# A change to a kernel

A Trainium2 kernel in Tile. Each change is traced through the code before it is run; then its result is given, and at the end why.

## The inputs

From the reference program:

~~~python
D_MODEL = 1024
BATCH = 1
SEQ = 2048
DEPTH = 2
D_MIX = D_MODEL
GLA_HEADS = 4
GLA_DK = 64
GLA_DV = 128
GLA_WIDTH = GLA_HEADS * GLA_DV
GLA_KEY_WIDTH = GLA_HEADS * GLA_DK
GLA_GATE_RANK = 16
GLA_GATE_TEMP = 16.0
GLA_CHUNK = 64
MLA_HEADS = 4
MLA_NOPE = 128
MLA_ROPE = 64
MLA_QK = MLA_NOPE + MLA_ROPE
MLA_DV = 128
MLA_WIDTH = MLA_HEADS * MLA_DV
MLA_Q_RANK = 256
MLA_KV_RANK = 128
ROPE_THETA = 10000.0
Q_BLOCK = 128
EPS = 1e-6
IN_SPLITS = (GLA_KEY_WIDTH, GLA_KEY_WIDTH, GLA_WIDTH, GLA_GATE_RANK, GLA_WIDTH,
             MLA_Q_RANK, MLA_KV_RANK, MLA_ROPE, MLA_WIDTH)
D_IN = sum(IN_SPLITS)
kernel_name = "hymba_gla_mla_hybrid_trunk"
_drawn_inputs = setup_inputs
def setup_inputs(seed: int = 0) -> dict:
    key = jax.random.key(seed)
    ks = jax.random.split(key, 16)
    f32 = jnp.float32
    def w(k, shape, fan_in):
        return jax.random.normal(k, shape, f32) * (fan_in ** -0.5)
    def gain(k, shape):
        return 1.0 + 0.02 * jax.random.normal(k, shape, f32)
    x = jax.random.normal(ks[0], (BATCH, SEQ, D_MODEL), f32)
    offsets = jax.random.randint(ks[1], (BATCH, 1), 0, 1024, dtype=jnp.int32)
    positions = offsets + jnp.arange(SEQ, dtype=jnp.int32)[None, :]
    return {
        "x": x,
        "positions": positions,
        "norm_g": gain(ks[2], (DEPTH, D_MODEL)),
        "w_in": w(ks[3], (DEPTH, D_MODEL, D_IN), D_MODEL),
        "w_gla_gate_up": w(ks[4], (DEPTH, GLA_GATE_RANK, GLA_KEY_WIDTH), GLA_GATE_RANK),
        "b_gla_gate": 0.01 * jax.random.normal(ks[5], (DEPTH, GLA_KEY_WIDTH), f32),
        "gla_norm_g": gain(ks[6], (DEPTH, GLA_DV)),
        "mla_q_norm_g": gain(ks[7], (DEPTH, MLA_Q_RANK)),
        "w_uq": w(ks[8], (DEPTH, MLA_Q_RANK, MLA_HEADS * MLA_QK), MLA_Q_RANK),
        "mla_kv_norm_g": gain(ks[9], (DEPTH, MLA_KV_RANK)),
        "w_ukv": w(ks[10], (DEPTH, MLA_KV_RANK, MLA_HEADS * (MLA_NOPE + MLA_DV)), MLA_KV_RANK),
        "q_head_g": gain(ks[11], (DEPTH, MLA_QK)),
        "k_head_g": gain(ks[12], (DEPTH, MLA_QK)),
        "w_out": w(ks[13], (DEPTH, D_MIX, D_MODEL), D_MIX),
    }
def setup_inputs(seed=0):
    import zlib
    import numpy as np
    out = dict(_drawn_inputs(seed))
    spreads = {}
    factors = {'b_gla_gate': 8.0,
     'gla_norm_g': 4.583,
     'mla_q_norm_g': 8.0,
     'mla_kv_norm_g': 8.0,
     'q_head_g': 8.0,
     'k_head_g': 8.0}
    for name, (base, spread) in spreads.items():
        noise = np.random.default_rng([zlib.crc32(name.encode()), seed]).standard_normal(out[name].shape)
        drawn = base * np.exp(spread * noise) if base else spread * noise
        out[name] = __import__('jax').numpy.asarray(drawn.astype(out[name].dtype))
    for name, factor in factors.items():
        out[name] = (out[name] * factor).astype(out[name].dtype)
    return out
~~~

## The kernel

This version passes the check below. Parts that the changes do not touch are left out, as marked.

~~~python
import math
from contextlib import ExitStack
import numpy as np
import concourse.bass as bass
import concourse.tile as tile
from concourse import mybir
from concourse._compat import with_exitstack
F32 = mybir.dt.float32
F32R = mybir.dt.float32r
I32 = mybir.dt.int32
AF = mybir.ActivationFunctionType
ALU = mybir.AluOpType
AX = mybir.AxisListType
PSUM = bass.MemoryType.PSUM
DRAM = bass.MemoryType.DRAM
P = 128
S = 2048
D = 1024
NT = S // P
KT = D // P
DEPTH = 2
# ... lines 22 to 26 left out
QD = 512
NQD = S // QD
# ... lines 29 to 40 left out
def trunk(ctx: ExitStack, tc: tile.TileContext, x, xT, xt, positions, w_mi, w_qk, w_v, w_gt, w_mg, pk, w3s,
          w_uq, w_ukv, w_out, consts, out):
    nc = tc.nc
    V, A, T, G = nc.vector, nc.scalar, nc.tensor, nc.gpsimd
    def dma(o, i):
        nc.sync.dma_start(out=o, in_=i)
    cp = ctx.enter_context(tc.tile_pool(name="cp", bufs=1))
# ... lines 48 to 50 left out
    dp = ctx.enter_context(tc.tile_pool(name="dp", bufs=1, space=DRAM))
# ... lines 52 to 57 left out
    ones = cp.tile([P, 2], F32, name="ones")
    kpe = cp.tile([P, NT, 64], F32, name="kpe")
    cos = cp.tile([P, NT, 32], F32, name="cos")
    sin = cp.tile([P, NT, 32], F32, name="sin")
    nsin = cp.tile([P, NT, 32], F32, name="nsin")
    v3 = cp.tile([P, NT, 3], F32, name="v3")
# ... lines 64 to 70 stand in the diff
    def unit(shape, dt, name):
        return up.tile(shape, dt, tag="u", name=name)
    def tr(o, i):
        k = i.shape[0]
        T.transpose(o, i, ident[:k, :k])
    def mm3(o, lh, ll, rh, rl, start, stop):
        T.matmul(o, lhsT=lh, rhs=rh, start=start, stop=False)
        T.matmul(o, lhsT=lh, rhs=rl, start=False, stop=False)
        T.matmul(o, lhsT=ll, rhs=rh, start=False, stop=stop)
    def rsq(pool, v, n, y, tag, bufs=2):
        l = pool.tile([P, n], F32, tag=tag + "l", name="rl", bufs=bufs)
        A.activation(out=l, in_=v, func=AF.Ln)
        y0 = pool.tile([P, n], F32, tag=tag + "y", name="ry", bufs=bufs)
        A.activation(out=y0, in_=l, func=AF.Exp, scale=-0.5)
        q = pool.tile([P, n], F32, tag=tag + "q", name="rq", bufs=bufs)
        V.tensor_tensor(out=q, in0=y0, in1=y0, op=ALU.mult)
        V.tensor_tensor(out=q, in0=q, in1=v, op=ALU.mult)
        V.tensor_scalar(out=q, in0=q, scalar1=-0.5, scalar2=1.5, op0=ALU.mult, op1=ALU.add)
        V.tensor_tensor(out=y, in0=y0, in1=q, op=ALU.mult)
    def addeps(v):
        V.tensor_scalar(out=v, in0=v, scalar1=EPS, scalar2=None, op0=ALU.add)
    def logsig(pool, z, n, tag, bufs=2, a=None):
        if a is None:
            a = pool.tile([P, n], F32, tag=tag, name="ls_a", bufs=bufs)
        A.activation(out=a, in_=z, func=AF.Abs)
        A.activation(out=a, in_=a, func=AF.Exp, scale=-1.0)
        A.activation(out=a, in_=a, func=AF.Ln, bias=1.0)
        V.scalar_tensor_tensor(out=a, in0=z, scalar=0.0, in1=a, op0=ALU.min, op1=ALU.subtract)
# ... lines 99 to 106 left out
        V.tensor_scalar(out=m, in0=z, scalar1=r, scalar2=None, op0=ALU.mult)
        logsig(pool, m, 512, tag, a=a)
        A.activation(out=a, in_=a, func=AF.Exp)
        V.tensor_tensor(out=a, in0=m, in1=a, op=ALU.mult)
        return a
    od = [dp.tile([P, 512], F32, name=f"od{t}") for t in range(NT)]
    G.memset(ones, 1.0)
# ... lines 114 to 116 left out
    def rotary(pool, ps):
# ... lines 118 to 121 left out
        V.tensor_tensor(out=ang, in0=pos.unsqueeze(2).broadcast_to([P, NT, 32]),
                        in1=cst[:, C_IF:C_IF + 32].unsqueeze(1).broadcast_to([P, NT, 32]), op=ALU.mult)
        kk = pool.tile([P, NT, 32], F32, tag="osn", name="kk")
        magic = 1.5 * 2.0 ** 23
        V.tensor_scalar(out=kk, in0=ang, scalar1=float(np.float32(1.0 / (2 * math.pi))), scalar2=magic,
                        op0=ALU.mult, op1=ALU.add)
        V.tensor_scalar(out=kk, in0=kk, scalar1=-magic, scalar2=None, op0=ALU.add)
        rest = 2 * math.pi
        for i in range(5):
# ... lines 131 to 135 left out
            V.scalar_tensor_tensor(out=ang, in0=kk, scalar=-c, in1=ang, op0=ALU.mult, op1=ALU.add)
            rest -= c
        lim = 3.1415925
        V.tensor_scalar(out=ang, in0=ang, scalar1=lim, scalar2=-lim, op0=ALU.min, op1=ALU.max)
        V.tensor_scalar(out=kk, in0=ang, scalar1=-1.0, scalar2=None, op0=ALU.mult)
        V.tensor_tensor(out=kk, in0=ang, in1=kk, op=ALU.max)
        V.tensor_scalar(out=kk, in0=kk, scalar1=-1.0, scalar2=math.pi / 2, op0=ALU.mult, op1=ALU.add)
        A.activation(out=cos, in_=kk, func=AF.Sin)
        tc.keep_in_program_order(A.activation(out=sin, in_=ang, func=AF.Sin))
        tc.keep_in_program_order(A.preload_act_table_set("natural_log_exp_and_others"))
        V.tensor_scalar(out=nsin, in0=sin, scalar1=-1.0, scalar2=None, op0=ALU.mult)
    def rope(eng, pool, o, i, n, c, s, ns, tag, u=None):
# ... lines 148 to 155 left out
        eng.tensor_tensor(out=o, in0=u, in1=w, op=ALU.add)
    def layer_g8(l):
        r = smalls[l]
        r["pk"] = lp.tile([P, 142], F32, name="pk")
        dma(r["pk"][:, 0:14], pk[l, :, 0:14])
        r["g8"], r["glag"], r["mqg"], r["mkvg"] = (r["pk"][:, a:b] for a, b in ((0, 8), (8, 9), (9, 11), (11, 12)))
    def layer_small(l):
        r = smalls[l]
        dma(r["pk"][:, 14:142], pk[l, :, 14:142])
# ... lines 165 to 167 left out
        dma(w3, w3s[l])
# ... lines 169 to 175 left out
        def finish():
            sc = 192.0 ** -0.5
            tc.keep_in_program_order(V.tensor_tensor(out=r["gqk"], in0=qk2[:, 0:1], in1=qk2[:, 1:2], op=ALU.mult))
            tc.keep_in_program_order(V.tensor_scalar(out=r["gqk"], in0=r["gqk"], scalar1=sc, scalar2=None, op0=ALU.mult))
            tc.keep_in_program_order(V.tensor_scalar(out=r["gqr"], in0=r["gqr"], scalar1=sc, scalar2=None, op0=ALU.mult))
        r["finish"] = finish
    def wchunk(stage, kk, src, cols, n, name, scale, lo=None, us=None, halves=(0, 1)):
        us, pieces = wpieces(stage, kk, src, cols, n, name, scale, lo, us, halves)
# ... lines 184 to 187 left out
    def wpieces(stage, kk, src, cols, n, name, scale, lo=None, us=None, halves=(0, 1)):
# ... lines 189 to 192 left out
        def load(half, k0):
# ... lines 194 to 198 left out
            if laid:
                dma(st, src[:, half * 4 + k0:half * 4 + k0 + kk, :])
                return
            for c, c_src, w in cols:
                dma(st[:, :, c:c + w], src[r0:r0 + kk * P, c_src:c_src + w].rearrange("(k p) c -> p k c", p=P))
        def split(half, k0):
            st = sts.pop((half, k0))
            hi, ll = us["h", half][:, k0:k0 + kk, :], us["l", half][:, k0:k0 + kk, :]
            if scale[0] == "rows":
                for k in range(kk):
                    g = scale[1][:, half * 4 + k0 + k:half * 4 + k0 + k + 1]
                    if lo is G and (k0 + k) % 2 == 1:
                        G.tensor_scalar(out=st[:, k, :], in0=st[:, k, :], scalar1=g, scalar2=None, op0=ALU.mult)
                        A.activation(out=hi[:, k, :], in_=st[:, k, :], func=AF.Copy)
                        G.tensor_tensor(out=ll[:, k, :], in0=st[:, k, :], in1=hi[:, k, :].bitcast(F32),
                                        op=ALU.subtract)
                        continue
                    A.activation(out=hi[:, k, :], in_=st[:, k, :], func=AF.Copy, scale=g)
                    V.scalar_tensor_tensor(out=ll[:, k, :], in0=st[:, k, :], scalar=g,
                                           in1=hi[:, k, :].bitcast(F32), op0=ALU.mult, op1=ALU.subtract)
            elif half == 0 and lo is V:
                A.activation(out=hi, in_=st, func=AF.Copy, scale=scale[1])
                V.scalar_tensor_tensor(out=ll, in0=st, scalar=scale[1], in1=hi.bitcast(F32),
                                       op0=ALU.mult, op1=ALU.subtract)
            else:
                if half == 0:
                    A.activation(out=st, in_=st, func=AF.Copy, scale=scale[1])
# ... lines 226 to 229 left out
    def split_small(stage, src, n, g, hi, lo):
        sv = stage()[:, 0:n]
        dma(sv, src)
        A.activation(out=hi, in_=sv, func=AF.Copy, scale=g)
        V.scalar_tensor_tensor(out=lo, in0=sv, scalar=g, in1=hi.bitcast(F32), op0=ALU.mult, op1=ALU.subtract)
# ... lines 235 to 257 left out
    def block(o, hT, us, n, ins=None):
        for k in range(KT):
            wh, wl = wk(us, k, n)
            mm3(o[:, 0:n], hT[:, 0, k, :], hT[:, 1, k, :], wh, wl, k == 0, k == KT - 1)
            for f in (ins or {}).get(k, ()):
                f()
    def open_work(st, l):
        wp = st.enter_context(tc.tile_pool(name=f"wp{l}", bufs=2, reuse_waits="tile"))
        pp = st.enter_context(tc.tile_pool(name=f"pp{l}", bufs=1, space=PSUM, reuse_waits="tile"))
        return wp, pp
    def acc(pp, name):
        return pp.tile([P, 512], F32, tag="acc", name=name, bufs=4)
    def gps(pp, shape, name):
        return pp.tile(shape, F32, tag="g", name=name, bufs=3)
    def x_tile(wp, name):
        return wp.tile([P, D], F32, tag="x", name=name, bufs=3)
    def hT_tile(name):
        return hp.tile([P, 2, KT, P], F32R, tag="hT", name=name)
    def x_src(l, t):
        return xt[t] if l == 0 else xd[t // 4][:, t % 4]
    def split_x(xs, hT, half, lo=None):
        ks = slice(half * 4, half * 4 + 4)
        xv = xs.rearrange("p (k c) -> p k c", k=KT)[:, ks, :]
        A.activation(out=hT[:, 0, ks, :], in_=xv, func=AF.Copy)
        (lo or V).tensor_tensor(out=hT[:, 1, ks, :], in0=xv, in1=hT[:, 0, ks, :].bitcast(F32), op=ALU.subtract)
    def norm(pool, v, t, n):
        addeps(v)
        r = pool.tile([P, n], F32, tag=f"xs{n}", name="xs", bufs=1)
        rsq(pool, v, n, r, f"xr{n}", 1)
# ... lines 287 to 298 stand in the diff
        Z = w1.tile([P, 2, 256], F32, name="Z", bufs=1)
        V.memset(lr.bitcast(F32), 0.0)
        V.memset(lr[:, :, 0:3:2, 16:17].bitcast(F32), 1.0)
        V.memset(Z, 0.0)
        lrTs, las, gts, lns, ops, qks, vps, glas = ({} for _ in range(8))
        xs, sss, hTs = {}, {}, dict(hT01)
        def prep_x(t):
            xs[t] = x_tile(wp, "xt")
            for ks in ((slice(0, 512), slice(512, 1024)) if l == 0 and t == 0 else (slice(0, D),)):
                dma(xs[t][:, ks], x_src(l, t).rearrange("p k c -> p (k c)")[:, ks])
        def prep_h(t, half):
            if half == 0:
                hTs[t] = hT_tile("hT")
            split_x(xs[t], hTs[t], half)
        def norm_load(t):
# ... lines 314 to 330 stand in the diff
            V.tensor_scalar(out=lt[:, 0:3:2, 0:16], in0=mi[:, 448:464].unsqueeze(1).broadcast_to([P, 2, 16]),
                            scalar1=r, scalar2=None, op0=ALU.mult)
            V.scalar_tensor_tensor(out=lt[:, 1, 0:16], in0=mi[:, 448:464], scalar=r, in1=lt[:, 0, 0:16].bitcast(F32),
                                   op0=ALU.mult, op1=ALU.subtract)
            v = v3[:, t, :]
            jk = w1.tile([P, 256], F32, tag="jk", name="jk", bufs=1)
            A.activation(out=jk, in_=mi[:, 0:256], func=AF.Square, scale=1.0 / 16.0, accum_out=v[:, 0:1])
            A.activation(out=jk[:, 0:128], in_=mi[:, 256:384], func=AF.Square, scale=128.0 ** -0.5,
                         accum_out=v[:, 1:2])
            A.activation(out=jk[:, 128:192], in_=mi[:, 384:448], func=AF.Square, scale=192.0 ** -0.5,
                         accum_out=v[:, 2:3])
            V.tensor_scalar(out=v, in0=v, scalar1=rt[:, t, 2:3], scalar2=EPS, op0=ALU.mult, op1=ALU.add)
            r2 = w1.tile([P, 2], F32, name="r2")
            rsq(w1, v[:, 0:2], 2, r2, "lr2")
            V.tensor_scalar(out=r2, in0=r2, scalar1=r, scalar2=None, op0=ALU.mult)
            ln = w1.tile([P, 512], F32, tag="vs", name="ln")
# ... lines 347 to 351 left out
        def lat_t(t):
            ps = gps(pp, [P, 4, P], "tp")
            ln = lns.pop(t)
# ... lines 355 to 357 left out
        def gates_a(t):
            ps = gps(pp, [P, 4, P], "tp")
            tr(ps[0:96, 0, :], lr[:, t % 2].rearrange("p a b -> p (a b)").bitcast(F32))
            lrT = w1.tile([96, P], F32R, name="lrT", bufs=1)
            A.activation(out=lrT, in_=ps[0:96, 0, :], func=AF.Copy)
            lrTs[t] = lrT
        def gates_b(t):
            lg = gps(pp, [P, 512], "lg")
            T.matmul(lg[:, 0:256], lhsT=lrTs.pop(t), rhs=sm["w3"], start=True, stop=True)
            la = logsig(w1, lg[:, 0:256], 256, "la", 1)
            lah = w1.tile([P, 2, 256], F32R, name="lah", bufs=1)
# ... lines 369 to 371 left out
        def gates_c(t):
            la, lah = las.pop(t)
            bp = gps(pp, [P, 512], "bp")
            for i in range(2):
                T.matmul(bp[:, 0:256], lhsT=tri_r, rhs=lah[:, i, :], start=(i == 0), stop=(i == 1))
            for p in range(2):
                T.matmul(bp[:, 256 + 2 * p:258 + 2 * p], lhsT=la[:, p * P:(p + 1) * P], rhs=ind,
                         start=True, stop=True)
            ep = w1.tile([P, 256], F32, name="ep", bufs=1)
            en = w1.tile([P, 256], F32, name="en", bufs=1)
            es = w1.tile([P, 2, 2], F32, name="es", bufs=3)
            A.activation(out=ep, in_=bp[:, 0:256], func=AF.Exp)
            A.activation(out=en, in_=bp[:, 0:256], func=AF.Exp, scale=-1.0)
# ... lines 385 to 387 left out
        def gla_b(t, qk):
            ep, en, es = gts.pop(t)
            qkp = w1.tile([P, 512], F32, name="qkp", bufs=1)
# ... lines 391 to 395 left out
            if t > 0:
                dd = w1.tile([P, 2], F32, name="dd")
                V.tensor_tensor(out=dd, in0=es[:, :, 0], in1=e2p[0], op=ALU.mult)
                Tt = w1.tile([P, 2, 256], F32, name="Tt", bufs=1)
# ... lines 400 to 410 left out
        def gla_qT(t):
            qkp, kq = glas[t]["qkp"], glas[t]["kq"]
            ps = gps(pp, [P, 4, P], "tp")
            for j in range(4):
                tr(ps[:, j, :], qkp[:, j * P:(j + 1) * P])
            qkT = w1.tile([P, 4, P], F32, name="qkT", bufs=1)
# ... lines 417 to 422 left out
        def gla_at(t):
            qkT = glas[t]["qkT"]
            am = w1.tile([P, 4, P], F32, name="am", bufs=1)
            ats = [gps(pp, [P, 2, P], "at") for _ in range(2)]
            for p in range(2):
                for r in range(2):
                    rows = slice(r * 64, r * 64 + 64)
                    T.matmul(ats[r][:, p, :], lhsT=qkT[rows, 2 + p, :], rhs=qkT[rows, p, :],
# ... lines 431 to 435 left out
        def gla_v(t, vp):
            vs = w1.tile([P, 512], F32, tag="vs", name="vs")
            A.activation(out=vs, in_=vp, func=AF.Copy, scale=rt[:, t, 0:1])
            vr = wp.tile([P, 2, 512], F32R, tag="stg", name="vr", bufs=3)
            A.activation(out=vr[:, 0, :], in_=vp, func=AF.Copy, scale=rt[:, t, 0:1])
            V.tensor_tensor(out=vr[:, 1, :], in0=vs, in1=vr[:, 0, :].bitcast(F32), op=ALU.subtract)
            glas[t]["vs"], glas[t]["vr"] = vs, vr
        def gla_kv(t):
            Tt, kq, vr = glas[t]["Tt"], glas[t]["kq"], glas[t]["vr"]
            kv = gps(pp, [P, 2, 256], "kv")
# ... lines 446 to 448 left out
            for rows, cols in ((slice(0, 64), slice(0, 128)), (slice(64, 128), slice(128, 256))):
                if t == 0:
                    V.tensor_copy(Z[rows, :, cols], kv[rows, :, cols])
                else:
                    V.tensor_tensor(out=Z[rows, :, cols], in0=kv[rows, :, cols], in1=Tt[rows, :, cols],
                                    op=ALU.add)
        def gla_o(t):
            gl = glas.pop(t)
            Tr, kq, am, vs = gl["Tr"], gl["kq"], gl["am"], gl["vs"]
            op = acc(pp, "op")
            if t > 0:
                for p in range(2):
                    qs, o = slice(p * P, (p + 1) * P), op[:, p * 256:(p + 1) * 256]
                    for i, (a, b) in enumerate(((0, 0), (0, 1), (1, 0))):
                        T.matmul(o, lhsT=kq[:, 2 + a, qs], rhs=Tr[:, b, p, :], start=(p == 0 and i == 0), stop=False,
                                 skip_group_check=True)
            for h in range(HEADS):
                T.matmul(op[:, h * P:(h + 1) * P], lhsT=am[:, h, :], rhs=vs[:, h * P:(h + 1) * P],
                         start=(t == 0 and h == 0), stop=(h == HEADS - 1), skip_group_check=True)
            v4 = w1.tile([P, 4], F32, name="v4")
            jk = w1.tile([P, 256], F32, tag="jk", name="jk", bufs=1)
            for h in range(HEADS):
                A.activation(out=jk[:, 0:128], in_=op[:, h * P:(h + 1) * P], func=AF.Square,
                             scale=128.0 ** -0.5, accum_out=v4[:, h:h + 1])
            addeps(v4)
            r4 = w1.tile([P, 4], F32, name="r4")
            rsq(w1, v4, 4, r4, "r4")
            osn = w1.tile([P, 512], F32, tag="osn", name="osn")
# ... lines 477 to 479 left out
            dma(od[t], osn)
        def tail(t):
            return {3: [lambda: gla_kv(t)], 5: [lambda: gla_o(t)]}
        def go(f, *a):
            return lambda: f(*a)
        def merge(*ds):
            r = {}
            for d in ds:
                for k, v in d.items():
                    r.setdefault(k, []).extend(v)
            return r
        boot = {}
        tri = None
        def pair(p):
            a, b = 2 * p, 2 * p + 1
            more = b + 1 < NT
            bt = [{k[1]: v for k, v in boot.items() if k[0] == i and p == 0} for i in range(4)]
# ... lines 497 to 511 stand in the diff
                tc.keep_in_program_order(V.tensor_copy(pos_f, pos_i))
            if p == 2 and l == 0:
                rotary(w1, gps(pp, [P, 512], "pps"))
            wl = {}
            if not more:
                for which, blks in (("gt", (2, 3)), ("mg", (4, 5))):
                    pc = wi_pieces(l, which, pool_stage(wp, 2)(512))
                    for i, (load, split) in enumerate(pc):
                        wl.setdefault(blks[i // 2], {})[2 + 4 * (i % 2)] = [load, split]
            qk = acc(pp, "qk")
            block(qk, hTs[a], wi["qk"], 512,
                  merge({1: [go(lat_t, a)], 4: [go(gates_c, a)], 5: [go(gates_a, b)]}, bt[2], wl.get(2, {}),
                        {0: [go(prep_x, b + 1)], 2: [go(norm_load, b + 1)] if l == 0 else []} if more else {}))
            gla_b(a, qk)
            vp = acc(pp, "vp")
            block(vp, hTs[a], wi["v"], 512,
                  merge({1: [go(gates_b, b), go(lat_t, b)], 3: [go(gla_qT, a)], 6: [go(gla_at, a)], 7: [go(gates_c, b)]}, bt[3],
                        wl.get(3, {})))
# ... lines 530 to 542 stand in the diff
                xs[0] = x_tile(wp, "xt")
                xh = lambda i: dma(xs[0][:, i * 512:(i + 1) * 512],
                                   xt[0].rearrange("p k c -> p (k c)")[:, i * 512:(i + 1) * 512])
                xh(0)
                layer_g8(0)
                pm = wi_pieces(0, "mi", boot_stage("mi"))
# ... lines 549 to 554 left out
                prep_x(1)
                norm_load(0)
                norm_load(1)
                dma(cst[:, 0:C_MASK], consts[:, 0:C_MASK])
# ... lines 559 to 561 left out
                dma(cst[:, C_MASK:C_KEPT], consts[:, C_MASK:C_KEPT])
                tri = w1.tile([P, P], F32, tag="ss1", name="tri", bufs=1)
                dma(tri, consts[:, C_TRI:C_TOT])
                dma(pos_i, positions.rearrange("a (t p) -> (a t) p", p=P))
                prep_h(0, 0)
                pm[0][1]()
                prep_h(0, 1)
# ... lines 569 to 571 left out
                prep_h(1, 0)
                norm_s(0)
                norm_s(1)
                prep_h(1, 1)
# ... lines 576 to 589 left out
        gt = acc(pp, "gt")
        block(gt, pass2.hT[0], wi["gt"], 512, merge(tail(NT - 1), {0: [go(pass2.prep, l, wp, 1)]}))
        return gt
    class pass2:
        hT = {}
        @staticmethod
        def prep(l, wp, t):
            hf = x_tile(wp, "hf2")
            dma(hf, x_src(l, t).rearrange("p k c -> p (k c)"))
            hT = hT_tile("hT2")
            hv = hf.rearrange("p (k c) -> p k c", k=KT)
# ... lines 601 to 604 left out
        def run(l, wp, pp, w2, gt0, lat):
            sm = smalls[l]
            go = lambda f, *a: (lambda: f(*a))
# ... lines 608 to 614 left out
            gens = Gens(l, w2, lambda name: acc(pp, name).rearrange("p (a b) -> p a b", a=2),
                        lambda: gps(pp, [P, 2, 256], "tp"), alloc_q,
                        lambda: stage("stg")[:, 0, :], 1, lat)
            for b in range(NT // 4):
                ts_ = slice(4 * b, 4 * b + 4)
                rope(G, w2, kpe[:, ts_, :], kpe[:, ts_, :], 4, cos[:, ts_, :], sin[:, ts_, :], nsin[:, ts_, :],
# ... lines 621 to 623 left out
            for k in range(2):
                for c in range(2):
                    cs = slice(c * 384, c * 384 + 384)
                    uqs.append(go(split_small, gens.ast, w_uq[l, k * P:(k + 1) * P, cs], 384, sm["mqg"][:, k:k + 1],
                                  uq[:, 0, k, cs], uq[:, 1, k, cs]))
            qlats = {}
            def qlat(t):
# ... lines 631 to 633 left out
                G.tensor_copy(lh, lat[:, 0:2, tok])
                G.tensor_tensor(out=ll, in0=lat[:, 0:2, tok], in1=lh.bitcast(F32), op=ALU.subtract)
                qlats[t] = lh, ll
            def queries(t):
                lh, ll = qlats.pop(t)
# ... lines 639 to 643 left out
                for c in range(2):
                    qp = (acc(pp, "qp") if c else pp.tile([P, 512], F32, tag="tp", name="qp"))[:, 0:384]
# ... lines 646 to 649 left out
                for h, qp in enumerate(qps):
                    A.activation(out=qs[:, h, :], in_=qp, func=AF.Square, scale=192.0 ** -0.5, accum_out=v4[:, h:h + 1])
                addeps(v4)
                rsq(w2, v4, HEADS, r4, "rq")
                for h, qp in enumerate(qps):
# ... lines 655 to 657 left out
                    else:
                        A.activation(out=qs[:, h, 0:128], in_=qp[:, 0:128], func=AF.Copy, scale=r4[:, h:h + 1])
# ... lines 660 to 675 left out
                ps = gps(pp, [P, 4, P], "tp")
# ... lines 677 to 691 left out
            def at(p, blk, k, f):
                ins.setdefault((p, blk), {}).setdefault(k, []).append(f)
# ... lines 694 to 704 left out
            for p in range(NT // 2):
                a, b = 2 * p, 2 * p + 1
                more = b + 1 < NT
# ... lines 708 to 813 left out
    def phase_b(l, pre, lat):
        sm = smalls[l]
        goff, gratio, slead, slast, vlead, ypos = PACE[l]
        with tc.tile_pool(name=f"bp{l}", bufs=2, reuse_waits="tile") as bpl, \
                tc.tile_pool(name=f"bps{l}", bufs=1, space=PSUM, reuse_waits="tile") as bps:
# ... lines 819 to 822 left out
                        lambda: bps.tile([P, 2, 256], F32, tag="tp", name="tp", bufs=NTP), alloc_q,
# ... lines 824 to 877 left out
            def values(h, g):
# ... lines 879 to 889 left out
                    ps = bps.tile([P, 2, 256], F32, tag="tp", name="tp", bufs=NTP)
# ... lines 891 to 912 left out
                for kp in range(g + 1):
# ... lines 914 to 918 left out
                    for j in range(2):
# ... lines 920 to 925 left out
                        T.matmul(o[:, s], lhsT=vh, rhs=pl[:, j, s], start=False, stop=(last and j == 1))
                    yield 0.64
                    if kp == max(0, g - 2):
                        ps = bps.tile([P, 2, 256], F32, tag="tp", name="tp", bufs=NTP)
# ... lines 930 to 937 left out
                dma(yd[g // 2][:, 4 + h, q0:q0 + QG], yT)
# ... lines 939 to 970 left out
            def gate_rest():
                z = pre.rest
                sg = silu(None, z[:, 0, :], "sg", a=z[:, 1, :])
                dma(gd[NT - 1], sg)
# ... lines 975 to 977 left out
            def wtile():
                return bpl.tile([P, 512], F32, tag="stg", name="stg", bufs=NSTG)
            def load_a11():
                us = wchunk(lambda hf, k0: wtile().unsqueeze(1), 1, w_out[l], [(0, 0, 512)], 512, f"A11{l}",
                            ("gla", sm["glag"]), G, halves=(0,))
                wo["A11"] = us["h", 0], us["l", 0]
            def load_s1():
                hi, lo = wo["S1"] = unit([P, 4, 512], F32R, f"S1h{l}"), unit([P, 4, 512], F32R, f"S1l{l}")
                for k in range(4):
                    t, u = wtile(), wtile()
                    dma(t, w_out[l][k * P:(k + 1) * P, 512:1024])
                    dma(u, w_out[l][512 + k * P:512 + (k + 1) * P, 512:1024])
                    V.scalar_tensor_tensor(out=u, in0=t, scalar=sm["glag"], in1=u, op0=ALU.mult, op1=ALU.add)
                    A.activation(out=hi[:, k, :], in_=u, func=AF.Copy)
                    G.tensor_tensor(out=lo[:, k, :], in0=u, in1=hi[:, k, :].bitcast(F32), op=ALU.subtract)
# ... lines 993 to 995 left out
            for k, (h, g) in enumerate(steps):
# ... lines 997 to 1023 left out
                vg_ = values(h, g)
            load_s1()
            def ypre(i):
                u = unit([P, 2, 2, QD], F32R, f"y{l}{i}")
                for j in range(2):
                    st = bpl.tile([P, 512], F32, tag="stg", name="stg", bufs=NSTG)
                    dma(st, yd[0][:, 2 * i + j, :])
                    A.activation(out=u[:, j, 0, :], in_=st, func=AF.Copy)
                    G.tensor_tensor(out=u[:, j, 1, :], in0=st, in1=u[:, j, 0, :].bitcast(F32), op=ALU.subtract)
# ... lines 1033 to 1037 left out
            yu.append(ypre(1))
            return yu
    def phase_c(l, wc, pp, yu):
        more = l + 1 < DEPTH
        if more:
# ... lines 1043 to 1055 stand in the diff
            return t
        def wput(name, k, t, lo, scale=None):
            hi, ll = W[name][0][:, k, :], W[name][1][:, k, :]
            if scale is None:
                A.activation(out=hi, in_=t, func=AF.Copy)
                lo.tensor_tensor(out=ll, in0=t, in1=hi.bitcast(F32), op=ALU.subtract)
            else:
                A.activation(out=hi, in_=t, func=AF.Copy, scale=scale)
                V.scalar_tensor_tensor(out=ll, in0=t, scalar=scale, in1=hi.bitcast(F32), op0=ALU.mult,
                                       op1=ALU.subtract)
        def wmake(name):
            if name not in W:
                new = (lambda n: wc.tile([P, 4, 512], F32R, tag="wx", name=n, bufs=2)) if name == "A22" else \
                    (lambda n: unit([P, 4, 512], F32R, n))
                W[name] = new(f"{name}h{l}"), new(f"{name}l{l}")
        def n2(k):
            wmake("N2")
# ... lines 1073 to 1075 left out
            V.tensor_tensor(out=t, in0=t, in1=W["S1"][1][:, k, :].bitcast(F32), op=ALU.subtract)
            wput("N2", k, t, G)
        def s3(k):
            wmake("S3")
            t, u = wload(0, k), wload(1, k)
# ... lines 1081 to 1088 stand in the diff
                G.tensor_tensor(out=t, in0=t, in1=W["N2"][part][:, k, :].bitcast(F32), op=ALU.add)
            wput("S4", k, t, G)
        def a22(k):
            wmake("A22")
            wput("A22", k, wload(1, 4 + k), G)
        ra, rb, rc = {}, {}, {}
        def yload(q, half):
            t = hp.tile([P, 4, 512], F32, tag="hT", name="yr")
# ... lines 1097 to 1103 stand in the diff
            A.activation(out=y[:, 0, :], in_=t, func=AF.Copy)
            V.tensor_tensor(out=y[:, 1, :], in0=t, in1=y[:, 0, :].bitcast(F32), op=ALU.subtract)
        def fetch(p, j, k):
            q0, q1 = 2 * p, 2 * p + 1
            name = prods[j]
            if name == "M1" and p > 0:
                cload(p, j, q0, k)
            elif name in ("M6", "M3"):
                cload(p, j, q1, 4 + k)
            elif name == "M2":
                cload(p, j, q0, 4 + k)
        def right(p, j, k):
            name = prods[j]
            tt = lambda o, a, b, op: V.tensor_tensor(out=o, in0=a, in1=b, op=op)
            if name == "M1":
# ... lines 1119 to 1121 left out
                t = rc.pop((p, j, k))
            elif name == "M5":
                t = ra[p][:, k, :]
                tt(t, rb[p][:, k, :], t, ALU.subtract)
            elif name == "M6":
                t, b, c = ra[p][:, k, :], rb[p][:, k, :], rc.pop((p, j, k))
                tt(t, t, c, ALU.subtract)
                tt(b, c, b, ALU.subtract)
            elif name == "M7":
                t = rb[p][:, k, :]
            elif name == "M3":
                t = rc.pop((p, j, k))
            elif name == "M2":
                t, a = rc.pop((p, j, k)), ra[p][:, k, :]
                tt(a, a, t, ALU.add)
# ... lines 1137 to 1188 stand in the diff
        def prep_h(t, half):
            if half == 0:
                hT01[t] = hT_tile("hT")
            ks = slice(half * 4, half * 4 + 4)
# ... lines 1193 to 1206 stand in the diff
                pc = []
                def begin(which=which, pc=pc):
                    width = COLS[which][1]
                    pc.extend(wi_pieces(l + 1, which, lambda half, k0: wtile().unsqueeze(1)[:, :, 0:width], 1, G))
                def piece(i, pc=pc):
                    pc[i][0]()
                    pc[i][1]()
# ... lines 1214 to 1224 stand in the diff
            opload(0, 0, i)
        for k in range(4):
            right(0, 0, k)
# ... lines 1228 to 1234 stand in the diff
                    banks[tag, i] = pp.tile([P, 512], F32, tag=tag, name="co", bufs=4)
            wh, wl = W[left[name]]
# ... lines 1237 to 1244 stand in the diff
                        right(*nxt, 1)
                    elif k < 3:
                        right(*nxt, k + 1)
                    opload(*nxt, k)
                if name == "M4" and p == 0 and k == 0:
                    rb[1], ra[1] = yload(3, 0), yload(2, 0)
                for f in jobs.get((p, j, k), ()):
                    f()
            def mul(i, k):
# ... lines 1254 to 1256 left out
                for a, b, c in ((wh, 0, 0), (wh, 1, 1), (wl, 0, 2)):
                    T.matmul(o, lhsT=a[:, k, cs], rhs=y[:, b, :], start=(fresh and k == 0 and c == 0),
                             stop=(k == 3 and c == 2), skip_group_check=True)
            if nxt:
# ... lines 1261 to 1267 left out
            else:
                for i in range(4):
                    for k in range(4):
                        mul(i, k)
                        if k == 0:
# ... lines 1273 to 1279 stand in the diff
            with tc.tile_pool(name=f"wc{l}", bufs=2, reuse_waits="tile") as wc, \
                    tc.tile_pool(name=f"pc{l}", bufs=1, space=PSUM, reuse_waits="tile") as pc, \
                    tc.manual_schedule(engines=PEO):
                hT01 = phase_c(l - 1, wc, pc, yu)
        if l == DEPTH:
            break
        with tc.tile_pool(name=f"lt{l}", bufs=1, reuse_waits="tile") as ltp:
            lat = ltp.tile([P, 3, S], F32, name="lat")
            with ExitStack() as st:
                wp, pp = open_work(st, l)
                with tc.manual_schedule(engines=PEO):
                    with tc.tile_pool(name=f"w1{l}", bufs=2, reuse_waits="tile") as w1:
                        gt = pass1(l, wp, pp, w1, lat, hT01)
                    with tc.tile_pool(name=f"w2{l}", bufs=2, reuse_waits="tile") as w2:
                        pre = pass2.run(l, wp, pp, w2, gt, lat)
# ... lines 1295 to 1310 left out
def _laid(inputs):
    a = dict(inputs)
    a["xT"] = inputs["x"][0].T
    a["xt"] = np.asarray(inputs["x"][0]).reshape(NT, P, KT, P).transpose(0, 3, 2, 1)
# ... lines 1315 to 1317 left out
    for name, c in groups.items():
        a[name] = w[:, :, c].reshape(DEPTH, KT, P, len(c)).transpose(0, 2, 1, 3)
    by = lambda n, k: np.asarray(inputs[n]).reshape(DEPTH, -1, P)[:, 0:k].transpose(0, 2, 1)
    qg, kg = (np.asarray(inputs[n]) for n in ("q_head_g", "k_head_g"))
    every = lambda v: np.broadcast_to(v[:, None, :], (DEPTH, P, v.shape[1]))
    a["smalls"] = np.concatenate([by("norm_g", 8), by("gla_norm_g", 1), by("mla_q_norm_g", 2), by("mla_kv_norm_g", 1),
                                  qg[:, 0:P, None], kg[:, 0:P, None], every(qg[:, P:]), every(kg[:, P:])], axis=2)
# ... lines 1325 to 1331 left out
def kernel(**inputs):
# ... lines 1333 to 1343 left out
    args.append(nc.dram_tensor("out", (D, S), F32, kind="ExternalOutput").ap())
# ... lines 1345 to 1347 left out
    return np.ascontiguousarray(r.results[0]["out"].T)[None]
~~~

## The check

Each version is built for the chip and then run in the instruction-level simulator with its race detector on. The run must end, and the outputs must be finite and agree with the reference within bounds. A version can fail by a data race, a semaphore race, a deadlock, NaN or inf, wrong values, a read of memory that it has not written, or a refusal by the build. The simulator fills memory that was never written with NaN and refuses most reads of bytes that still belong to an earlier tile. Tile gives a tile its slot at its first write; tiles of one tag take their slots in the order in which the code first writes them, while other ready work may be reordered; a deadlock over slots is found when the kernel is built.

## Change 1, to the kernel above

~~~diff
--- before.py
+++ after.py
@@ -64,7 +64,6 @@
     rt = cp.tile([P, NT, 3], F32, name="rt")
     x0 = xT.rearrange("(k p) s -> p k s", p=P)
     xd = [dp.tile([P, 4, KT, P], F32, name=f"xd{q}") for q in range(NQD)]
-    sd = [dp.tile([P, QD], F32, name=f"sd{q}") for q in range(NQD)]
     gd = [dp.tile([P, 512], F32, name=f"gd{t}") for t in range(NT)]
     yd = [dp.tile([P, KT, QD], F32, name=f"yd{q}") for q in range(NQD)]
     qd = [dp.tile([P, HEADS, 2, 192], F32, name=f"qd{g}") for g in range(NG)]
@@ -287,12 +286,11 @@
         V.tensor_copy(rt[:, t:t + n, 0], r)
         V.tensor_scalar(out=rt[:, t:t + n, 1], in0=r, scalar1=0.125, scalar2=None, op0=ALU.mult)
         V.tensor_tensor(out=rt[:, t:t + n, 2], in0=r, in1=r, op=ALU.mult)
-    def norm4(pool, ps, ss, q):
-        for i in range(4):
-            T.matmul(ps[:, 2 * i:2 * i + 2], lhsT=ss[:, i * P:(i + 1) * P], rhs=ones, start=True, stop=True)
-        v = pool.tile([P, 4], F32, tag="xv", name="xv")
-        V.tensor_scalar(out=v, in0=ps[:, 0:8:2], scalar1=1.0 / D, scalar2=None, op0=ALU.mult)
-        norm(pool, v, 4 * q, 4)
+    def norm1(pool, ps, ss, t):
+        T.matmul(ps[:, 0:2], lhsT=ss, rhs=ones, start=True, stop=True)
+        v = pool.tile([P, 1], F32, tag="xv", name="xv")
+        V.tensor_copy(v, ps[:, 0:1])
+        norm(pool, v, t, 1)
     def pass1(l, wp, pp, w1, lat, hT01):
         sm = smalls[l]
         lr = w1.tile([P, 2, 3, 32], F32R, name="lr", bufs=1)
@@ -314,17 +312,20 @@
             sss[t] = x_tile(wp, "xn") if t == 1 else w1.tile([P, D], F32, tag="xn", name="xn", bufs=1)
             dma(sss[t], x[t * P:(t + 1) * P, :])
         def norm_s(t):
+            if l > 0:
+                sq = w1.tile([P, D], F32, tag="xn", name="xn", bufs=1)
+                A.activation(out=sq, in_=xs[t], func=AF.Square, scale=1.0 / 32.0)
+                sss[t] = w1.tile([P, P], F32, tag="ss", name="ss", bufs=1)
+                V.tensor_reduce(out=sss[t], in_=sq.rearrange("p (k c) -> p c k", k=KT), axis=AX.X, op=ALU.add)
+                return
             if t % 2 == 0:
                 sss["v"] = w1.tile([P, 2], F32, tag="xv", name="xv")
             xn, v = sss.pop(t), sss["v"]
             A.activation(out=xn, in_=xn, func=AF.Square, scale=1.0 / 32.0, accum_out=v[:, t % 2:t % 2 + 1])
             if t % 2:
                 norm(w1, v, t - 1, 2)
-        def load_s(q):
-            sss[q] = w1.tile([P, QD], F32, tag="ss", name="ss", bufs=1)
-            dma(sss[q], sd[q])
-        def norm_q(q):
-            norm4(w1, pp.tile([P, 8], F32, tag="tp", name="tp"), sss.pop(q), q)
+        def norm_m(t):
+            norm1(w1, pp.tile([P, 8], F32, tag="tp", name="tp"), sss.pop(t), t)
         def lat_chain(t, mi):
             lt = lr[:, t % 2]
             r = rt[:, t, 0:1]
@@ -497,15 +498,13 @@
             mi = acc(pp, "mi")
             block(mi, hTs[a], wi["mi"], 464,
                   merge(bt[0], tail(a - 1) if p else {}, {0: [go(prep_h, b, 0)], 2: [go(prep_h, b, 1)]} if p else {},
-                        {}))
+                        {4: [go(norm_m, b)]} if l > 0 and p else {}))
             lat_chain(a, mi)
             if p == 0:
                 sm["finish_w3"]()
                 if l == 0:
                     A.activation(out=tri_r, in_=tri, func=AF.Copy)
             mi = acc(pp, "mi")
-            if l > 0 and p % 2 == 1 and more:
-                load_s(p // 2 + 1)
             block(mi, hTs[b], wi["mi"], 464, merge({3 if p else 5: [go(gates_a, a)], 6 if p else 7: [go(gates_b, a)]}, bt[1]))
             lat_chain(b, mi)
             if p == 1 and l == 0:
@@ -530,13 +529,13 @@
             gla_v(a, vp)
             qk = acc(pp, "qk")
             block(qk, hTs[b], wi["qk"], 512,
-                  merge(tail(a), {0: [go(prep_x, b + 2)], 3: [go(norm_s, b + 1), go(norm_load, b + 2)] if l == 0 else [], 6: [go(prep_h, b + 1, 0)]} if more
+                  merge(tail(a), {0: [go(prep_x, b + 2)], 3: [go(norm_s, b + 1)] + [go(norm_load, b + 2)] * (l == 0), 6: [go(prep_h, b + 1, 0)]} if more
                         else {0: [go(pass2.prep, l, wp, 0)]}, wl.get(4, {})))
             gla_b(b, qk)
             vp = acc(pp, "vp")
             block(vp, hTs[b], wi["v"], 512,
                   merge({3: [go(gla_qT, b)], 6: [go(gla_at, b)]},
-                        {0: [go(prep_h, b + 1, 1)], 4: [go(norm_s, b + 2)] if l == 0 else [go(norm_q, p // 2 + 1)] if p % 2 else []} if more else {}, wl.get(5, {})))
+                        {0: [go(prep_h, b + 1, 1)], 3: [go(norm_m, b + 1)] * (l > 0), 4: [go(norm_s, b + 2)]} if more else {}, wl.get(5, {})))
             gla_v(b, vp)
         with tc.manual_schedule(engines=BOOT):
             if l == 0:
@@ -1043,13 +1042,13 @@
             layer_g8(l + 1)
             layer_small(l + 1)
         g = smalls[l]["glag"]
-        hT01, ac = {}, {}
+        hT01 = {}
         rh, ops, banks = {}, {}, {}
-        prods = ["M1", "M5", "M6", "M7", "M3", "M2", "M4"]
+        prods = ["M1", "M5", "M6", "M3", "M7", "M2", "M4"]
         left = {"M1": "A11", "M5": "S1", "M6": "N2", "M7": "S3", "M3": "S4", "M2": "A12", "M4": "A22"}
         W = wo
         def wtile():
-            return wc.tile([P, 512], F32, tag="ws", name="ws", bufs=6)
+            return wc.tile([P, 512], F32, tag="ws", name="ws", bufs=4)
         def wload(c, r):
             t = wtile()
             dma(t, w_out[l][r * P:(r + 1) * P, c * 512:(c + 1) * 512])
@@ -1081,8 +1080,8 @@
             G.tensor_tensor(out=t, in0=t, in1=u, op=ALU.subtract)
             wput("S3", k, t, None, g)
         def s4(k):
+            wmake("S4")
             wmake("A12")
-            wmake("S4")
             t = wload(0, 4 + k)
             wput("A12", k, t, G)
             for part in range(2):
@@ -1097,7 +1096,7 @@
             dma(t, yd[q][:, 4 * half:4 * half + 4, :])
             return t
         def cload(p, j, q, k):
-            t = rc[p, j, k % 4] = wc.tile([P, 512], F32, tag="rc", name="rc", bufs=4)
+            t = rc[p, j, k % 4] = wc.tile([P, 512], F32, tag="rc", name="rc", bufs=3)
             dma(t, yd[q][:, k, :])
         def rput(p, j, k, t):
             y = rh[p, j, k] = wc.tile([P, 2, QD], F32R, tag="y", name="y", bufs=6)
@@ -1137,52 +1136,34 @@
             else:
                 t = ra[p][:, k, :]
             rput(p, j, k, t)
-        sc = {(n, i): dp.tile([P, QD], F32, name=f"sc{n}{i}") for n in ("M1", "M5", "M6") for i in range(4)} \
-            if l == 0 else kept[0]
-        kept[0] = sc
         def place(p, name, i):
             q0, q1 = 2 * p, 2 * p + 1
             return {"M1": (q0, i), "M5": (q1, 4 + i), "M6": (q1, i), "M7": (q1, 4 + i), "M3": (q1, i),
                     "M2": (q0, i), "M4": (q0, 4 + i)}[name]
         adds = {"M7": "M5", "M3": "M6", "M2": "M1"}
+        homes = {"M1": "s1", "M5": "s5", "M6": "s2", "M4": "s5"}
         def opload(p, j, i):
             name = prods[j]
+            if name in adds:
+                return
             q, m = place(p, name, i)
-            t = ops[p, j, i] = wc.tile([P, QD], F32, tag="xc", name="xc", bufs=7)
-            if name in adds:
-                dma(t, sc[adds[name], i])
-            elif l == 0:
+            t = ops[p, name, i] = wc.tile([P, QD], F32, tag=homes[name], name="xc", bufs=4)
+            if l == 0:
                 dma(t, x0[:, m, q * QD:(q + 1) * QD])
             else:
                 dma(t.rearrange("p (a c) -> p a c", a=4), xd[q][:, :, m, :])
         def evict(p, j, i, ps):
             name = prods[j]
             q, m = place(p, name, i)
-            t = ops.pop((p, j, i))
+            t = ops[p, adds.get(name, name), i]
             V.tensor_tensor(out=t, in0=ps, in1=t, op=ALU.add)
-            if (name, i) in sc:
-                dma(sc[name, i], t)
+            if name in adds.values():
                 return
-            if not more:
+            if more:
+                dma(xd[q][:, :, m, :], t.rearrange("p (a c) -> p a c", a=4))
+            else:
                 dma(out[m * P:(m + 1) * P, q * QD:(q + 1) * QD], t)
-                return
-            dma(xd[q][:, :, m, :], t.rearrange("p (a c) -> p a c", a=4))
-            n = ac.setdefault(q, [0, None])
-            n[0] += 1
-            if n[0] == 1:
-                n[1] = wc.tile([P, QD], F32, tag="ac", name="ac", bufs=1)
-                A.activation(out=n[1], in_=t, func=AF.Square)
-                return
-            sq = wc.tile([P, QD], F32, tag="sq", name="sq", bufs=1)
-            A.activation(out=sq, in_=t, func=AF.Square)
-            G.tensor_tensor(out=n[1], in0=n[1], in1=sq, op=ALU.add)
-            if n[0] == KT:
-                dma(sd[q], n[1])
-        def norm0():
-            ss = wc.tile([P, QD], F32, tag="xc", name="ss", bufs=7)
-            dma(ss, sd[0])
-            norm4(wc, pp.tile([P, 512], F32, tag="cb", name="co", bufs=4), ss, 0)
-        xs = {}
+        xs, sss = {}, {}
         def prep_x(t, half):
             xs[t, half] = wtile()
             dma(xs[t, half].rearrange("p (k c) -> p k c", k=4), x_src(l + 1, t)[:, half * 4:half * 4 + 4, :])
@@ -1193,14 +1174,20 @@
             xv = xs.pop((t, half)).rearrange("p (k c) -> p k c", k=4)
             A.activation(out=hT01[t][:, 0, ks, :], in_=xv, func=AF.Copy)
             V.tensor_tensor(out=hT01[t][:, 1, ks, :], in0=xv, in1=hT01[t][:, 0, ks, :].bitcast(F32), op=ALU.subtract)
+            A.activation(out=xv, in_=xv, func=AF.Square, scale=1.0 / 32.0)
+            if half == 0:
+                sss[t] = wc.tile([P, 512], F32, tag="rc", name="ss", bufs=3)[:, 0:2 * P].rearrange("p (a c) -> p a c", a=2)
+            V.tensor_reduce(out=sss[t][:, half, :], in_=xv.rearrange("p k c -> p c k"), axis=AX.X, op=ALU.add)
+            if half:
+                V.tensor_tensor(out=sss[t][:, 0, :], in0=sss[t][:, 0, :], in1=sss[t][:, 1, :], op=ALU.add)
         go = lambda f, *a: (lambda: f(*a))
         jobs = {}
         def at(p, j, k, *fs):
             jobs.setdefault((p, j, k), []).extend(fs)
         for k in range(4):
             at(0, 0, k, go(n2, k))
-            at(0, 1 + k // 2, k % 2 * 2, go(s3, k))
-            at(0, 2 + k // 2, k % 2 * 2 + 1, go(s4, k))
+            at(0, 1 + k // 2, k % 2 * 2, go(s4, k))
+            at(0, 2 + k // 2, k % 2 * 2 + 1, go(s3, k))
             at(0, 4, k, go(a22, k))
         if more:
             for n, which in enumerate(("mi", "qk")):
@@ -1214,11 +1201,11 @@
                 at(1, 2 + 2 * n, 0, begin)
                 for i in range(8):
                     at(1, 2 + 2 * n + i // 4, i % 4, go(piece, i))
+            at(1, 5, 3, go(prep_x, 0, 0), go(prep_x, 0, 1))
+            at(1, 6, 0, go(prep_x, 1, 0), go(prep_x, 1, 1))
             for t in range(2):
-                for half in range(2):
-                    at(1, 5, 3, go(prep_x, t, half))
-                    at(1, 6, 1 + t, go(prep_h, t, half))
-            at(1, 6, 0, norm0)
+                at(1, 6, 1 + t, go(prep_h, t, 0), go(prep_h, t, 1))
+                at(1, 6, 3, lambda t=t: norm1(wc, pp.tile([P, 512], F32, tag="ca", name="co", bufs=4), sss[t][:, 0, :], t))
         seq = [(p, j) for p in range(2) for j in range(7)]
         ra[0], rb[0] = yload(0, 0), yload(1, 0)
         for i in range(4):
@@ -1228,7 +1215,7 @@
         for n, (p, j) in enumerate(seq):
             name = prods[j]
             nxt = seq[n + 1] if n + 1 < len(seq) else None
-            tag = "cb" if name in ("M5", "M3", "M2") else "ca"
+            tag = ("ca", "cb")[(name in ("M5", "M3", "M2")) ^ p]
             fresh = name in ("M1", "M5", "M2")
             for i in range(4):
                 if fresh:
@@ -1237,8 +1224,6 @@
             def step(k):
                 if nxt:
                     if k == 0:
-                        if nxt == (1, 1):
-                            pass
                         for kk in range(4):
                             fetch(*nxt, kk)
                         right(*nxt, 0)
@@ -1273,7 +1258,6 @@
                             step(i)
                     evict(p, j, i, banks[tag, i])
         return hT01
-    kept = [None]
     hT01 = {}
     for l in range(DEPTH + 1):
         if l > 0:
~~~

### Trace

1. Hunks in diff order.
   - `sd` DRAM list removed.
   - `norm4` becomes `norm1`: one matmul, `xv` [P,1].
   - Pass 1: for l>0, `norm_s` squares `xs[t]` into `xn` (bufs=1) and reduces into `ss` [P,128] (bufs=1). `norm_m` uses PSUM tag `tp`. `load_s`/`norm_q` are gone.
   - Pair scheduling: `norm_m(b)` in the first mi block, `norm_s(b+1)` in qk of b, `norm_m(b+1)` and `norm_s(b+2)` in v of b.
   - Phase C: `prods` swaps M7 and M3; `ws` 6→4; `wmake` order in `s4`; `rc` 4→3.
   - Scratch `sc` and tags `xc`, `ac`, `sq` are replaced by `s1`, `s5`, `s2`, 4 buffers each.
   - `prep_h` adds squares into `ss` (tag `rc`); `s3`/`s4` jobs trade places; `prep_x`/`norm1` jobs are re-timed; `ca`/`cb` swap for p=1; `kept` removed.

2. Does `norm1` compute the mean square? `scale=1.0 / 32.0` under Square gives x²/1024. `"p (k c) -> p c k"` reduced over X leaves [channel partition, token]. `T.matmul(ps[:, 0:2], lhsT=ss, rhs=ones` sums over partitions and puts tokens on output partitions. `V.tensor_copy(v, ps[:, 0:1])` is one PSUM input to SBUF, and `norm` adds eps through `addeps`. The old 1/D factor is replaced by 1/32². Operands are F32, and two output columns fit one bank.

3. Is every `rt[:, t]` of layer 1 written before use?
   - p=0: t=0,1 come from phase C.
   - p=0, b=1: qk of b runs `norm_s(2)`, v of b runs `norm_m(2)` at 3 and `norm_s(3)` at 4. In p=1 (a=2, b=3), `norm_m(3)` runs in the first mi block at 4. `lat_chain(2)` follows that block; `lat_chain(3)` comes later.
   - p=6 (b=13): `norm_s(14)`, `norm_m(14)`, `norm_s(15)`. p=7: `norm_m(15)`; `more` is false, so nothing runs past 15.
   The source `xs[t]` is loaded by `prep_x(b+1)` in qk of a and `prep_x(b+2)` at 0 in qk of b, each before its `norm_s`. All 16 are covered.

4. Can the single `ss` or `xn` buffer jam? `norm_m(b+1)` at 3 is the last reader of `ss`; `norm_s(b+2)` at 4 is the next writer. `xn` is free after its reduce. The matmul waits only for that reduce, which waits for Square and a DMA. The same alternation crosses into the next pair, `norm_m(b)` coming before the next `norm_s(b+1)`. `tp` has one slot, released by the copy to `v`. With `acc` 4 and `g` 3, banks total 8. No cycle.

5. Space in `w1`, layer 1: `xn` 4096 B and `ss` 512 B. Layer 0 already holds `xn` 4096 B and `ss1` 512 B (`tri`), and its `xs2`-style norm tags match the new `xs1` ones in kind. Layer 1 does not exceed what layer 0 visibly carries under those tags.

6. Space in `wc`, 2048 B per tile. Old, layer 0: xc 7 + ac 1 + sq 1 + ws 6 + rc 4 = 19, or 38912 B. New: 12 + ws 4 + rc 3 = 19, or 38912 B. Equal. Layer 1 reaches the same total without exceeding layer 0.

7. Does the product order still sum properly? At p=0 the banks go: M1 opens ca; M5 opens cb; M6 makes ca = M1+M6; M3 makes cb = M5+M3; M7 makes ca = M1+M6+M7; M2 reopens cb; M4 adds to ca. Outputs:
   - M3 adds the M6 tile (x+M1+M6), giving x+M1+M6+M5+M3.
   - M7 adds the M5 tile (x+M5).
   - M2 adds the M1 tile.
   - M4 adds x.
   These are the same four sums as before. Is the residual the right block? `place` gives M5 and M7 (q1, 4+i), M6 and M3 (q1, i), M1 and M2 (q0, i): each pair matches. On the right operand, M3 only pops `rc` and leaves `rb` alone, so M7 still reads the value M6 left.

8. Are the left factors ready? `s4(k)` runs at (0,1,0), (0,1,2), (0,2,0), (0,2,2); M3 is j=3. `s3` runs at (0,2,1), (0,2,3), (0,3,1), (0,3,3); M7 is j=4. `s4` reads N2[k], built at (0,0,k). A12 is needed at j=5. In p=1 the next layer's `mi` units start at j=2, when A11 and S1 are finished. `qk` starts at j=4, when N2 (j=2) and S4 (j=3) are finished. Before p=1 the left-factor units live are A11, S1, N2, S4, A12, S3, twelve in either order. The `up` size is left out, but demand does not grow. The swapped `wmake` lines only name tiles; slots come at first write, where `wput("A12"...)` precedes S4.

9. Do the `s` tags cycle? `s5` is first written by M5 p0, M4 p0, M5 p1, M4 p1. M4's `opload` falls in M2's steps, after M7's evict and its DMA read. M5 p1 loads during M1 p1, after M4 p0's evict. `s1` of p1 loads during M4 p0, after M2's evict. `s2` is freed at M3. For l=0 the source is `x0`; for l=1 `xd` is read and `out` written, so there is no aliasing.

10. `rc` has 3 slots, but `for kk in range(4): fetch(*nxt, kk)` asks for 4 before `right(*nxt, 0)`. Does the fourth DMA wait for something behind itself? It needs the release of tile 0, whose readers are the ops of `right(nxt, 0)` on Vector and Scalar. Those need `ra`/`rb`, tile 0, and a `y` slot. Of 6 `y` slots the current product holds 4, so one is free. None of these needs the fourth DMA or one queued behind it on sync. The readers sit on other engines and need nothing behind it, so a late DMA is only a stall, not a cycle. `PEO` is left out; its name and an ordering per engine leave this intact.

11. `ws` with 4 slots: `s3` holds two, pieces one at a time. `prep_x` takes two at (1,5,3) after the last piece and two at (1,6,0), exactly 4, and `prep_h(0)` follows without needing a fifth. These tiles read `xd[0]`, finished in p=0.

12. `ss` in `rc` at (1,6,1) and (1,6,2): M2's `rc` tiles were consumed during M7, and M4 fetches none, so two of three slots suffice. Square overwrites `xv` after both hT readers in program order; Tile tracks that write-after-read. Both halves of `sss[t]` are written before the add, and the add before the matmul at (1,6,3).

13. PSUM in p=1: M1 goes to cb, whose M2 p0 banks were evicted; M5 takes ca after M4 p0's evict. M4 p1 ends in cb, while `norm1` uses `ca`, free after M2. The norm matmul's start flag clears only its own bank, as the Trainium skill's PSUM page states, so M4's open groups survive. `banks[tag, i]` is refreshed by the fresh products.

14. No printed line uses the removed `sd`, `sc`, `kept` or `ac`; the unseen lines include the inner evict loop, whose call signature is unchanged. The riskiest new access is the fourth `rc` load against three slots, closed by `right(*nxt, 0)` needing only tile 0. Second is the `s5` reuse by M4, closed by M7's evict one product earlier. No fault was found; the forecast is a pass, with the residual risk in slot scheduling.

Verdict before the run: it passes the check (chance of passing: 80 in 100).

### Result

The version passed the check.

## Why change 1 passed

A near version deadlocked:

~~~text
DeadlockException: Deadlock detected!
Tile ws_13344 (needed by I-13345, InstActivation from kernel.py::1178) is waiting for a slot of tag 'ws' (without tag= or offset=, a tile's tag is its name) of pool 'wc1' (bufs=4); all of that tag's slots are held by ws_13299, ws_13301, ws_13323, ws_13325.
If the tiles on a line above must be live at the same time, raise bufs= for their tag or give some of them another tag.
  line 1330, in kernel: with tile.TileContext(nc, schedule_with_timeline_sim=True) as tc:
~~~

From that version to this one:

~~~diff
--- before.py
+++ after.py
@@ -1175,9 +1175,8 @@
             A.activation(out=hT01[t][:, 0, ks, :], in_=xv, func=AF.Copy)
             V.tensor_tensor(out=hT01[t][:, 1, ks, :], in0=xv, in1=hT01[t][:, 0, ks, :].bitcast(F32), op=ALU.subtract)
-            sq = wtile()
-            A.activation(out=sq.rearrange("p (k c) -> p k c", k=4), in_=xv, func=AF.Square, scale=1.0 / 32.0)
+            A.activation(out=xv, in_=xv, func=AF.Square, scale=1.0 / 32.0)
             if half == 0:
                 sss[t] = wc.tile([P, 512], F32, tag="rc", name="ss", bufs=3)[:, 0:2 * P].rearrange("p (a c) -> p a c", a=2)
-            V.tensor_reduce(out=sss[t][:, half, :], in_=sq.rearrange("p (k c) -> p c k", k=4), axis=AX.X, op=ALU.add)
+            V.tensor_reduce(out=sss[t][:, half, :], in_=xv.rearrange("p k c -> p c k"), axis=AX.X, op=ALU.add)
             if half:
                 V.tensor_tensor(out=sss[t][:, 0, :], in0=sss[t][:, 0, :], in1=sss[t][:, 1, :], op=ALU.add)
~~~

The tightest place is tag `ws` at the end of layer 0's phase C. `wtile` now has `bufs=4`. The jobs `at(1, 5, 3, go(prep_x, 0, 0), go(prep_x, 0, 1))` and `at(1, 6, 0, go(prep_x, 1, 0), go(prep_x, 1, 1))` first-write 2 + 2 = 4 tiles, through `xs[t, half] = wtile()`, before the first `prep_h` at (1, 6, 1). No slot is spare.

The line that keeps it right is `A.activation(out=xv, in_=xv, func=AF.Square, scale=1.0 / 32.0)`. It squares in the tile already held, after both writes to `hT01[t]` have read `xv`, and the reduce then reads `xv`.

The near version wrote the square to `sq = wtile()`, a fifth `ws` tile. Its message names an `InstActivation` that needs `ws_13344` while `ws_13299`, `ws_13301`, `ws_13323` and `ws_13325` hold all four slots of `wc1`; these are likely the four `prep_x` tiles. The Square would itself read its own `xv`, so that tile could not be released before it ran, and the other three were waiting for later `prep_h` calls.

The rule comes from the message and the stated check: a tile gets a slot at its first write, and only a release frees one. The build found the cycle, so no program reached a chip.

The trace in hindsight. The forecast was right. Step 11 decided it: 2 + 2 tiles make "exactly 4", and `prep_h(0)` follows "without needing a fifth". Step 12 adds the ordering that makes the overwrite of `xv` safe. Step 14 nevertheless named the `rc` load as the riskiest access, although `ws` was the tag that deadlocked one edit away.

Step 10 is false in one count: "the current product holds 4, so one is free". With 6 `y` slots, 6 − 4 = 2 are free; its conclusion stands.

Step 8 left the size of `up` open, step 10 leaned on the left-out `PEO`, and step 14 on the unseen evict loop. The pass settles these for the build and the simulator only.

To carry over. When a change lowers a tag's `bufs` and adds work on tiles of that tag, count the tiles held at the first new write, including the one the writing instruction still reads. Here four loads filled four slots, and squaring in place avoided a fifth.
